# A change to a kernel

A Trainium2 kernel in raw Bass. Each change is traced through the code before it is run; then its result is given, and at the end why.

## The inputs

From the reference program:

~~~python
D_MODEL = 1024
BATCH = 1
SEQ = 512
DEPTH = 1
MEM_LEN = 256
FOX_HEADS = 8
FOX_HEAD_DIM = 64
DSA_HEADS = 8
DSA_HEAD_DIM = 64
IDX_HEADS = 8
IDX_DIM = 64
MEM_HEADS = 4
MEM_HEAD_DIM = 128
BRANCH_WIDTH = 512
N_BRANCHES = 3
D_FF = 2816
ROPE_THETA = 10000.0
Q_BLOCK = 128
TOPK_MAX = 256
EPS = 1e-6
SPLIT_SIZES = (
    BRANCH_WIDTH, BRANCH_WIDTH, BRANCH_WIDTH,
    FOX_HEADS,
    BRANCH_WIDTH, DSA_HEAD_DIM, DSA_HEAD_DIM,
    IDX_HEADS * IDX_DIM, IDX_DIM, IDX_HEADS,
    BRANCH_WIDTH,
    N_BRANCHES * D_MODEL,
)
SPLIT_POINTS = tuple(int(v) for v in np.cumsum(SPLIT_SIZES)[:-1])
D_IN = int(sum(SPLIT_SIZES))
HEAD_DIM = 64
N_HEADS_A = 8
N_KV_A = 2
N_HEADS_B = 8
N_KV_B = 2
WIDTH_A = N_HEADS_A * HEAD_DIM
WIDTH_B = N_HEADS_B * HEAD_DIM
MIX_WIDTH = WIDTH_A + WIDTH_B
WINDOW = 128
GRID_W = 64
D_FF_2 = ((8 * D_MODEL + 3 * 256 - 1) // (3 * 256)) * 256
IN_COLS = (N_HEADS_A + 2 * N_KV_A + N_HEADS_B + 2 * N_KV_B) * HEAD_DIM
def setup_inputs(seed=0):
    out = dict(first_inputs(seed))
    for name, value in second_inputs(seed + 1).items():
        if name != "x":
            out[name + "_2"] = value
    return out
def setup_inputs(seed=0):
    import zlib
    import numpy as np
    out = dict(_drawn_inputs(seed))
    spreads = {}
    factors = {'ffn1_norm': 3.6,
     'mix_norm': 3.261,
     'mem_norm': 8.0,
     'fox_q_norm': 8.0,
     'fox_k_norm': 8.0,
     'dsa_q_norm': 8.0,
     'dsa_k_norm': 8.0,
     'mem_q_norm': 8.0,
     'mem_k_norm': 8.0,
     'ffn2_norm': 5.041,
     'sink_b_2': 64.0,
     'norm_mix_pre_2': 7.77,
     'q_norm_a_2': 8.0,
     'k_norm_a_2': 8.0,
     'group_norm_a_2': 8.0,
     'group_norm_b_2': 8.0,
     'norm_mix_post_2': 8.0,
     'norm_ffn_pre_2': 8.0,
     'norm_ffn_post_2': 8.0}
    for name, (base, spread) in spreads.items():
        noise = np.random.default_rng([zlib.crc32(name.encode()), seed]).standard_normal(out[name].shape)
        drawn = base * np.exp(spread * noise) if base else spread * noise
        out[name] = __import__('jax').numpy.asarray(drawn.astype(out[name].dtype))
    for name, factor in factors.items():
        out[name] = (out[name] * factor).astype(out[name].dtype)
    return out
~~~

## The kernel

This version passes the check below. Parts that the changes do not touch are left out, as marked.

~~~python
from contextlib import ExitStack
import concourse.bass as bass
from concourse import mybir
ALU = mybir.AluOpType
ACT = mybir.ActivationFunctionType
AX = mybir.AxisListType
F32 = mybir.dt.float32
F32R = mybir.dt.float32r
I32 = mybir.dt.int32
P = 128
D = 1024
S = 512
MEM = 256
FF = 2816
HD = 64
KC = D // P
FT = FF // P
TT = S // P
# ... lines 19 to 33 left out
(G_F1, G_MIX, G_MEM, G_F2, G_PRE2, G_GN, G_POST2, G_FPRE2, G_FPOST2) = range(0, 72, 8)
G_FQ, G_FK, G_DQ, G_DK, G_MQ, G_MK, G_QA, G_KA, G_BF = range(72, 81)
N_GAIN = 82
C_ID, C_ONE, C_BLK, C_ROT, C_CAUSAL, C_UP, C_LOW, C_FREQ, C_SIGN = (
# ... lines 38 to 41 left out
U_PREP = U_DN1 + FT
# ... lines 43 to 45 left out
U_BR = U_GATE + 24
# ... lines 47 to 50 left out
U_WO2 = U_B2 + 12
U_GU3 = U_WO2 + 8
U_DN3 = U_GU3 + 2 * FT
N_UNITS = U_DN3 + FT
RAW = 4
SPL = 2
def two_blocks(nc, t, out):
    ctx = ExitStack()
    with ctx:
        def sem(name):
            return ctx.enter_context(nc.semaphore(name))
        top = [(nc.sbuf_base + 63) // 64 * 64]
        def at(name, shape, addr, dt=F32):
            return nc.alloc_sbuf_tensor_at(name, shape, dt, offset=addr)
# ... lines 65 to 74 left out
        w_hi = place("w_hi", [P, SPL, D], F32R)
        w_lo = place("w_lo", [P, SPL, D], F32R)
        hT = place("hT", [P, KC, S])
# ... lines 78 to 80 left out
        gain = place("gain", [P, N_GAIN + 2])
# ... lines 82 to 94 left out
        W = [work[:, i, :] for i in range(10)]
# ... lines 96 to 98 left out
        ones = const[:, C_ONE:C_ONE + P]
# ... lines 100 to 102 left out
        u_at = base
        u_hi = at("u_hi", [P, KC, S], u_at, F32R)
        u_lo = at("u_lo", [P, KC, S], u_at + 16384, F32R)
# ... lines 106 to 109 left out
        a_at = o_at
# ... lines 111 to 141 left out
        MASKED_K = tiles("k0h", "k0l", "k1h", "k1l")
# ... lines 143 to 170 left out
        o2T = at("o2T", [P, KC, S], a_at)
        tab2 = at("tab2", [P, 4, S], a_at + 16384)
        b2a = a_at + 24576
        ast, b2a = lay("a_", b2a, MASKED_K + values_of(TT, 3 * HD))
        bst, b2a = lay("b_", b2a, MASKED_K + values_of(TT, 3 * HD))
        p2, e_at = lay("p2_", u_at, (("ph", [P, TT * S]), ("pl", [P, TT * S])))
        assert e_at <= o_at
        ast |= p2
        bst |= p2
        ast["off"] = bst["off"] = SPREAD
        qa2, qb2 = [], []
        for i in range(4):
            for name, q in (("a", qa2), ("b", qb2)):
                q.append((at(f"q2{name}h{i}", [P, S], b2a, F32R), at(f"q2{name}l{i}", [P, S], b2a + 2048, F32R)))
                b2a += 4096
        raw_a = at("raw_a", [P, 3, S], b2a)
# ... lines 187 to 192 stand in the diff
        c_dram = nc.dram_tensor("forget_sums", (2, HEADS, S), F32, kind="Internal").ap()
# ... lines 194 to 200 stand in the diff
        ld_const, ld_gain, ld_x, ld_pos, ld_mem, ld_tab, ld_sink, ld_c = (
            sem(n) for n in ("ld_const", "ld_gain", "ld_x", "ld_pos", "ld_mem", "ld_tab", "ld_sink",
                             "ld_c"))
        stored = [sem("stored0"), sem("stored1")]
        gain_zero, gain_t, gain_ready, const_r, xt_done, x_ready, trig, trig_a = (
            sem(n) for n in ("gain_zero", "gain_t", "gain_ready", "const_r", "xt_done", "x_ready", "trig",
                             "trig_a"))
        n_sq, n_acc, n_std, n_rec, n_t, n_hi, n_lo = (
            sem("n_" + n) for n in ("sq", "acc", "std", "rec", "t", "hi", "lo"))
        f_gate, f_up, f_silu, f_prod, f_hi, f_lo, f_tile, f_out = (
            sem("f_" + n) for n in ("gate", "up", "silu", "prod", "hi", "lo", "tile", "out"))
        h_sq, h_raw, h_sum, h_std, h_rec, h_out = (
            sem("h_" + n) for n in ("sq", "raw", "sum", "std", "rec", "out"))
        r_raw, r_rot, r_cos, r_sin, r_out = (sem("r_" + n) for n in ("raw", "rot", "cos", "sin", "out"))
        s_hi, s_lo = sem("s_hi"), sem("s_lo")
        v_raw, v_t = sem("v_raw"), sem("v_t")
        a_s, a_max, a_neg, a_shift, a_t, a_e, a_pl, a_pv, a_o, a_den, a_rec, a_out = (
            sem("a_" + n) for n in ("s", "max", "neg", "shift", "t", "e", "pl", "pv", "o", "den", "rec", "out"))
        iw_t, iw_ready, fg, fg_a, c_ready, c_one = (
            sem(n) for n in ("iw_t", "iw_ready", "fg", "fg_a", "c_ready", "c_one"))
        ix_s, ix_relu, ix_acc, tk_max, tk_rep, tk_mask = (
            sem(n) for n in ("ix_s", "ix_relu", "ix_acc", "tk_max", "tk_rep", "tk_mask"))
        g_sig, o_split_hi, o_split, b_mul, b_add, b_hi, b_lo, res = (
            sem(n) for n in ("g_sig", "o_split_hi", "o_split", "b_mul", "b_add", "b_hi", "b_lo", "res"))
        mt_done, m_ready, ot_done, o_ready_a, o_ready_b = (
            sem(n) for n in ("mt_done", "m_ready", "ot_done", "o_ready_a", "o_ready_b"))
# ... lines 227 to 234 left out
        def _(sp):
# ... lines 236 to 255 left out
            def ffn(u0, gate, up, down):
# ... lines 257 to 266 left out
                def rows(j, k):
                    slot = (d0 + k) % RAW
# ... lines 269 to 277 left out
            slot = U_PREP % RAW
# ... lines 279 to 291 left out
            for mp in range(4):
                for place, n in enumerate(BRANCH_ORDER):
                    k = 3 * mp + place
                    slot = (U_BR + k) % RAW
                    unit(U_BR + k, slot, raw_as(slot, 4), cols(t["w_branch"][0, n], mp * 2 * P, 2 * P))
            def w_out(u0, w):
                with sp.Fori(0, 2) as i:
                    for k in range(4):
                        panel(u0 + 4 * i + k, (u0 + k) % RAW, w, (4 * i + k) * P)
# ... lines 301 to 303 left out
            for p in range(12):
                slot = (U_B2 + p) % RAW
                j, ab = p // 2 - 1, p % 2
                if j < 0 or j == 4:
                    panel(U_B2 + p, slot, w2, (KA, KB, VA, VB)[p % 2 + 2 * (j == 4)])
                else:
                    a = (QA, QB)[ab] + j * HD
                    halves(U_B2 + p, slot, w2, (0, a), (HD, a + 4 * HD), HD)
            for m in range(KC):
                slot = (U_WO2 + m) % RAW
                sp.wait_ge(split_ready, U_WO2 + m - RAW + 1)
                for ab in range(2):
                    for e in range(2):
                        rows = t["w_out_2"][0][512 * ab + 256 * e:512 * ab + 256 * (e + 1), m * P:(m + 1) * P]
                        sp.dma_start(raw_as(slot, KC)[HALVES[e], 4 * ab:4 * ab + 4, :],
                                     rows.rearrange("(j r) n -> r j n", r=HD)).then_inc(raw_loaded[slot], 16)
            ffn(U_GU3, t["w_gate_2"][0], t["w_up_2"][0], t["w_down_2"][0])
            for i in range(TT):
                sp.wait_ge(o_ready_a, i + 1)
                sp.wait_ge(o_ready_b, i + 1)
                sp.dma_start(out[0, i * P:(i + 1) * P, :], out_tok[:, i % 2, :]).then_inc(stored[i % 2], 16)
# ... lines 325 to 331 stand in the diff
        RR_PREP, RR_MEM, RR_FOX, RR_B2 = 0, 2, 6, 10
        S_MEM, S_FOX, S_IDX, S_DSA, S_B2 = 0, 12, 24, 29, 35
        VR_PREP, VR_MEM, VR_FOX, VR_B2 = 0, 1, 5, 9
# ... lines 335 to 341 stand in the diff
            return 0, qt + 1
        def window(qt):
            return max(0, qt - 1), min(TT, qt + 2)
        def whole(qt):
            return 0, TT
# ... lines 347 to 358 left out
        def steps_of(heads):
            steps = []
            n = 0
            for h, job in enumerate(heads):
                nk = job["keys"](TT - 1)[1]
                for kb in range(nk):
                    steps.append((h, kb, kb, len(steps), n))
                    n += 1
                if job["sink"] is not None:
                    steps.append((h, nk, None, len(steps), n))
            return steps
        def last_step(steps, h):
            return max(x[3] for x in steps if x[0] == h and x[2] is not None)
# ... lines 372 to 407 left out
        KEY_A, KEY_B = 1, 0
        V_A, V_B, LAST_B, LAST_A = 8, 11, 9, 10
        b2_heads = []
        for j in range(4):
            for job in pair(ast, whole, q=qa2[j]):
# ... lines 413 to 418 stand in the diff
        PV_LAG = 2
        @block.gpsimd
        def _(pool):
            loaded_value, used_value = pool.alloc_register("loaded_value"), pool.alloc_register("used_value")
            def value(reg, v):
# ... lines 424 to 427 left out
            def split(u, k, count):
                first = isinstance(u, int) and u < SPL
                loaded = value(loaded_value, count)
                used = value(used_value, u - SPL + 1)
                pool.wait_ge(raw_loaded[k], 16)
                pool.wait_ge(raw_loaded[k], loaded)
                if not first:
                    pool.wait_ge(unit_done, used)
                s = k % SPL
                pool.tensor_scalar(w_hi[:, s, :], raw[:, k, :], 1.0, 1.0, ALU.mult, ALU.mult).then_inc(hi_done, 1)
                pool.wait_ge(hi_done, u + 1)
                pool.tensor_tensor(w_lo[:, s, :], raw[:, k, :], w_hi[:, s, :].bitcast(F32),
                                   ALU.subtract).then_inc(split_ready, 1)
# ... lines 441 to 448 left out
            def run(a, b):
                while a < b and a % RAW:
                    one(a)
                    a += 1
                if a < b - RAW:
                    n = (b - a) // RAW
                    with pool.Fori(0, n) as i:
                        for k in range(RAW):
                            split(RAW * i + (a + k), k, 16 * i + landed(a + k))
                    a += RAW * n
                for u in range(a, b):
                    one(u)
            def b2_low_parts():
                t0, b0 = A_B2[1], A_B2[2]
                for h, i, kb, t, b in steps_of(b2_heads):
                    if kb is None:
                        continue
                    job = b2_heads[h]
# ... lines 467 to 470 left out
                    pool.tensor_tensor(job["st"]["pl"][:, at_p], prob[b % 3][:, c],
                                       job["st"]["ph"][:, at_p].bitcast(F32), ALU.subtract).then_inc(a_pl, 1)
            for u in range(RAW):
                one(u)
            run(RAW, U_PREP)
            for u in range(U_PREP, U_MEM):
                one(u)
            run(U_MEM, U_B2)
# ... lines 479 to 487 stand in the diff
                slot = per[0] if per else 0
                pe.wait_ge(split_ready, u + 1)
                for c in range(KC):
                    if before:
                        before(c)
                    wh = w_hi[:, slot, c * P:(c + 1) * P]
                    wl = w_lo[:, slot, c * P:(c + 1) * P]
                    pe.matmul(outs[:, 0:n], wh, rhs_hi[:, c, :], start=(c == 0), stop=False)
                    pe.matmul(outs[:, 0:n], wh, rhs_lo[:, c, :], start=False, stop=False)
                    last = pe.matmul(outs[:, 0:n], wl, rhs_hi[:, c, :], start=False, stop=(c == KC - 1))
                last.then_inc(unit_done, 1)
            def panel(u, slot, b, rhs, before=None):
                unit_mm(u, bank[b], rhs[0], rhs[1], per=(slot,), before=before)
            def amid(c0, *steps):
                def before(c):
                    if c == c0:
                        for step in steps:
                            step()
                return before
            U = (u_hi, u_lo)
            def sum_chunk(ni, c, b, n=S, per=KC):
                pe.wait_ge(n_sq, ni * KC + c + 1)
                pe.matmul(bank[b][:, 0:n], ones, W[c % 2][:, 0:n], start=(c % per == 0),
# ... lines 511 to 517 stand in the diff
                    sum_chunk(ni, c, c // per, n, per)
            def norm_wait(ni):
                def before(c):
                    pe.wait_ge(n_lo, SPLITS[ni] * KC + c + 1)
                return before
            def ffn(fi, u0, ni):
                def two(it, first):
                    for k in range(2):
# ... lines 526 to 530 left out
                        if first:
                            hook = amid(7 if ni == N_F1 else 1, lambda: sum_total(ni, SUM_BANK)) if k else norm_wait(ni)
# ... lines 533 to 540 left out
                def down(j, slot, start, stop):
                    pe.wait_ge(split_ready, d0 + j + 1)
                    pe.wait_ge(f_lo, fi * FT + j + 1)
                    for m in (4, 5, 6, 7, 0, 1, 2, 3):
                        if start and m == 0:
                            pe.wait_ge(f_up, fi * FT + FT)
                        wh = w_hi[:, slot, m * P:(m + 1) * P]
                        wl = w_lo[:, slot, m * P:(m + 1) * P]
# ... lines 549 to 551 left out
                    last.then_inc(unit_done, 1)
# ... lines 553 to 557 left out
                pe.wait_ge(split_ready, d0 + FT - 1)
# ... lines 559 to 561 left out
                for m, k in order:
# ... lines 563 to 566 left out
                    wh = w_hi[:, k, m * P:(m + 1) * P]
                    wl = w_lo[:, k, m * P:(m + 1) * P]
# ... lines 569 to 585 left out
            def attend(done, heads, part="all", hooks={}):
# ... lines 587 to 809 left out
            def branches(it, first):
                for kk in range(6):
                    k = 6 * it + kk
                    n = BRANCH_ORDER[kk % 3]
                    slot = kk % SPL
# ... lines 815 to 831 left out
            def w_out(u0, rhs, r0, before=None, later=None):
                for i in range(2):
                    for k in range(4):
                        if i:
                            pe.wait_ge(res, r0 + k + 1)
                        m = 4 * i + k
                        panel(u0 + m, k % SPL, k, rhs, before if m == 0 else later(m) if later else None)
# ... lines 839 to 842 left out
            def mixer_in():
# ... lines 844 to 853 left out
                def turn_a(j):
                    pe.wait_ge(h_out, H_B2 + j + 1)
                    if j:
                        pe.wait_ge(r_out, R_B2 + 2 * j)
                    rotate(7, raw_a[:, j % 3, :])
                def first_key(c):
                    if c == 0:
                        pe.wait_ge(f_out, KC + 3)
                    norm_wait(N_PRE)(c)
# ... lines 863 to 868 left out
                pe.wait_ge(n_std, N_PRE + 1)
                panel(u + 3, 1, 5, U, amid(1, lambda: sum_a(0)))
                def hooks(p):
# ... lines 872 to 877 left out
                    else:
                        at_c = {6: lambda: turn_a(j)}
                    if p == 11:
                        at_c[5] = lambda: (pe.wait_ge(r_out, R_B2 + 9), attend(A_B2, b2_heads, part="first"))
                        at_c[7] = lambda: (pe.wait_ge(h_std, H_B2 + 5), values(VR_B2, 6, W[0]))
                    return lambda c: at_c[c]() if c in at_c else None
                for p in range(4, 12):
                    j = (p - 4) // 2
                    if p % 2 == 0:
                        pe.wait_ge(qa_raw, j + 1)
                    else:
                        pe.wait_ge(r_raw, RR_B2 + j + 1)
                    panel(u + p, p % SPL, 2 + p % 4, U, hooks(p))
                attend(A_B2, b2_heads, part="rest", hooks={
# ... lines 892 to 901 stand in the diff
            pe.wait_ge(n_std, N_FPOST + 2)
            pe.wait_ge(x_ready, 3 * KC)
            for i in range(TT):
                if i >= 2:
                    pe.wait_ge(o_ready_a, i - 1)
                    pe.wait_ge(o_ready_b, i - 1)
                for half in range(2):
                    for c in range(4):
                        last = pe.transpose(bank[2 * (i % 2) + half][:, c * P:(c + 1) * P],
                                            hT[:, 4 * half + c, i * P:(i + 1) * P], ident)
                    last.then_inc(ot_done, 1)
        @block.scalar
        def _(act):
            def copy(out_, in_, s, **kw):
                act.activation(out_, in_, ACT.Copy, **kw).then_inc(s, 1)
            def load_root():
                act.activation(root_one[:, 0:1], ones[:, 0:1], ACT.Sqrt)
            def squares(ni, src, ready, n=S):
                for c in range(KC):
                    ready(c)
                    if ni * KC + c >= 2:
                        act.wait_ge(n_acc, ni * KC + c - 1)
                    act.activation(W[c % 2][:, 0:n], src[:, c, :], ACT.Square).then_inc(n_sq, 1)
                load_root()
            def norm_std(ni, n=S, groups=1, b=0):
                act.wait_ge(n_acc, ni * KC + KC)
                for g in range(groups):
                    act.activation(W[2 + g][:, 0:n], bank[b + g][:, 0:n], ACT.Sqrt, scale=groups / D, bias=EPS).then_inc(n_std, 1)
            def norm_hi(ni, dst, n=S):
# ... lines 931 to 941 stand in the diff
                    if eager:
                        square(c)
                if not eager:
                    for c in range(KC):
                        square(c)
                load_root()
                norm_std(ni, b=b)
# ... lines 949 to 965 left out
            def head_square(i, u, b, sq, rw, n=S):
                act.wait_ge(unit_done, u + 1)
                act.activation(sq[:, 0:n], bank[b][:, 0:n], ACT.Square).then_inc(h_sq, 1)
                copy(rw[:, 0:n], bank[b][:, 0:n], h_raw)
            def head_std(i, b, sq, width, n=S):
                act.wait_ge(h_sum, i + 1)
                act.activation(sq[:, 0:n], bank[b][:, 0:n], ACT.Sqrt, scale=1.0 / width, bias=EPS).then_inc(h_std, 1)
            def raw_copy(u, b, dst):
                act.wait_ge(unit_done, u + 1)
                copy(dst, bank[b][:], r_raw)
            def value_copy(u, b, dst, n=S):
                act.wait_ge(unit_done, u + 1)
                copy(dst[:, 0:n], bank[b][:, 0:n], v_raw)
            def attend(done, heads, put, hooks={}):
                s0, t0, b0, h0, g0 = done
                steps = steps_of(heads)
                def exps(h, i, kb, t, b):
                    job = heads[h]
                    o = bank[T_BANKS[t % 3]]
                    act.wait_ge(a_t, t0 + t + 1)
                    if kb is None:
                        r, k = job["rows"], job["sink"]
                        act.activation(sink_e[r], o[r, :], ACT.Exp, bias=sink[r, k:k + 1]).then_inc(a_e, 1)
                        return
                    nk = job["keys"](TT - 1)[1]
                    q0, q1 = q_blocks(job["keys"], kb)
                    c = slice(q0 * P, q1 * P)
                    if b >= nk:
                        act.wait_ge(a_pv, b0 + b - nk + 1)
                    n, at_p = (q1 - q0) * P, job["st"]["off"][kb]
                    act.activation(job["st"]["ph"][:, at_p:at_p + n], o[:, 0:n], ACT.Exp)
                    if b >= 3:
                        act.wait_ge(a_pl, b0 + b - 2)
                    act.activation(prob[b % 3][:, c], o[:, 0:(q1 - q0) * P], ACT.Exp).then_inc(a_e, 1)
                def output(h):
                    job = heads[h]
                    r, o = job["rows"], bank[O_BANKS[h % 2]]
                    act.wait_ge(a_pv, b0 + last_block(steps, h))
                    size = group(heads)
                    if h % size == 0 and not (isinstance(g0, int) and g0 + h == 0):
                        act.wait_ge(a_rec, g0 + h // size)
                    act.activation(put(r, h // size), o[r, :], ACT.Copy)
                    act.activation(den[r], bank[DEN_BANK][:] if job["den"] is None else o[job["den"], :],
                                   ACT.Copy).then_inc(a_o, 1)
                ends = {last_step(steps, h): h for h in range(len(heads))}
                for x in range(len(steps) + PV_LAG + 1):
                    if x in hooks:
                        hooks[x]()
                    if x < len(steps):
                        exps(*steps[x])
                    if x - PV_LAG - 1 in ends:
                        output(ends[x - PV_LAG - 1])
# ... lines 1018 to 1021 left out
            def value_high(vt, b, st):
                act.wait_ge(v_t, vt + 1)
                for e in range(2):
                    last = act.activation(st["vh"][:, :, 2 * e * HD:(2 * e + 1) * HD],
                                          bank[b][:].rearrange("p (k n) -> p k n", k=TT)[:, :, e * HD:(e + 1) * HD],
                                          ACT.Copy)
                last.then_inc(s_hi, 1)
# ... lines 1029 to 1180 left out
            gained_hi(N_F2, G_F2, lambda c: act.wait_ge(res, c + 1))
# ... lines 1182 to 1184 left out
            def mixer_in():
                def square_a(j):
                    act.wait_ge(qa_raw, j + 1)
                    if j >= 2:
                        act.wait_ge(h_out, H_B2 + j - 1)
                    act.activation(W[7 + 2 * (j % 2)], raw_a[:, j % 3, :], ACT.Square).then_inc(h_sq, 1)
                def std_a(j):
                    head_std(H_B2 + j, 6, W[7 + 2 * (j % 2)], HD)
                def copy_b(j):
                    if j >= 2:
                        act.wait_ge(s_lo, S_B2 + 2 * (j - 2) + 1)
                    raw_copy(U_B2 + 2 * j + 1, (3, 5)[j % 2], raw_b[:, j % 2, :])
                def high_a(j):
                    act.wait_ge(r_out, R_B2 + 2 * j + 2)
                    if j == 0:
                        halves_high((ast["k0h"], ast["k1h"]), raw_a[:, 0, :], s_hi)
                    else:
                        copy(qa2[j - 1][0][:], raw_a[:, j % 3, :], s_hi)
                def high_b(j):
                    act.wait_ge(r_out, R_B2 + 2 * j + 1)
                    if j == 0:
                        halves_high((bst["k0h"], bst["k1h"]), raw_b[:, 0, :], s_hi)
                    else:
                        copy(qb2[j - 1][0][:], raw_b[:, j % 2, :], s_hi, scale=HD ** -0.5)
# ... lines 1209 to 1213 left out
                for j in range(1, 5):
                    high_b(j - 1)
                    high_a(j - 1)
                    std_a(j)
                    if j < 4:
                        square_a(j + 1)
# ... lines 1220 to 1233 stand in the diff
            norm_std(N_FPOST)
            for i in range(TT):
                act.wait_ge(ot_done, 2 * i + 2)
                if i >= 2:
# ... lines 1238 to 1240 left out
        def _(dve):
            def norm_recip(std_no, n=S, groups=1):
                for g in range(groups):
                    dve.wait_ge(n_std, std_no + g + 1)
                    dve.reciprocal(W[2 + g][:, 0:n], W[2 + g][:, 0:n]).then_inc(n_rec, 1)
            def norm_split(ni, std_no, src, g0, hi, lo, n=S, groups=1):
                norm_recip(std_no, n, groups)
                per = KC // groups
                def low(c):
                    dve.wait_ge(n_hi, SPLITS[ni] * KC + c + 1)
                    dve.tensor_tensor(lo[:, c, :], W[4 + c % 2][:, 0:n], hi[:, c, :].bitcast(F32),
                                      ALU.subtract).then_inc(n_lo, 1)
                dve.wait_ge(n_rec, std_no + groups)
                for c in range(KC):
                    if c >= 2:
                        dve.wait_ge(n_lo, SPLITS[ni] * KC + c - 1)
                    dve.scalar_tensor_tensor(out=W[4 + c % 2][:, 0:n], in0=src[:, c, :], scalar=gain[:, g0 + c:g0 + c + 1],
                                             in1=W[2 + c // per][:, 0:n], op0=ALU.mult, op1=ALU.mult).then_inc(n_t, 1)
                    if c:
                        low(c - 1)
                low(KC - 1)
            def gained_low(ni, g0, c):
                dve.wait_ge(n_hi, SPLITS[ni] * KC + c + 1)
                dve.scalar_tensor_tensor(out=u_lo[:, c, :], in0=hT[:, c, :], scalar=gain[:, g0 + c:g0 + c + 1],
                                         in1=u_hi[:, c, :].bitcast(F32), op0=ALU.mult, op1=ALU.subtract).then_inc(n_lo, 1)
            def add_square(ni, c):
                if c == 0:
                    return
# ... lines 1269 to 1275 stand in the diff
                def two(it, first):
                    for k in range(2):
                        f = 2 * it + k
                        u = u0 + 4 * it + 2 * k
                        if not first:
                            dve.wait_ge(f_lo, fi * FT + f - 1)
                        dve.wait_ge(unit_done, u + 1)
                        dve.tensor_tensor(W[k], bank[2 * k][:], W[2], ALU.mult).then_inc(f_gate, 1)
                        dve.wait_ge(unit_done, u + 2)
                        dve.tensor_tensor(W[4 + k], bank[2 * k + 1][:], W[2], ALU.mult).then_inc(f_up, 1)
                        dve.wait_ge(f_up, fi * FT + f + 1)
                        dve.wait_ge(f_silu, fi * FT + f + 1)
                        dve.tensor_tensor(W[8 + k], W[6 + k], W[4 + k], ALU.mult).then_inc(f_prod, 1)
                        dve.wait_ge(f_hi, fi * FT + f + 1)
                        dve.tensor_tensor(hid_lo[:, f, :], W[8 + k], hid_hi[:, f, :].bitcast(F32),
                                          ALU.subtract).then_inc(f_lo, 1)
# ... lines 1292 to 1296 left out
                for m in range(KC):
                    if m < KC - 1:
                        dve.wait_ge(f_tile, fi * (KC - 1) + m + 1)
                    else:
                        dve.wait_ge(unit_done, u0 + 3 * FT)
                    finish(m)
            def half_residual(m):
                dve.scalar_tensor_tensor(out=hT[:, m, :], in0=bank[m][:], scalar=0.5, in1=hT[:, m, :],
                                         op0=ALU.mult, op1=ALU.add).then_inc(f_out, 1)
            def head_norm(i, sq, rw, g, n=S):
# ... lines 1307 to 1309 left out
                dve.scalar_tensor_tensor(out=rw[:, 0:n], in0=rw[:, 0:n], scalar=gain[:, g:g + 1], in1=sq[:, 0:n],
                                         op0=ALU.mult, op1=ALU.mult).then_inc(h_out, 1)
            def rope(j, src, b, cos, sin, tmp, dst_):
                if src is dst_:
                    dve.wait_ge(r_rot, j + 1)
                dve.tensor_tensor(dst_, src, cos, ALU.mult).then_inc(r_cos, 1)
# ... lines 1316 to 1318 left out
                dve.tensor_tensor(tmp, bank[b][:], sin, ALU.mult).then_inc(r_sin, 1)
# ... lines 1320 to 1325 left out
            def attend(done, heads, put, part="all", hooks={}, lows=True):
                s0, t0, b0, h0, g0 = done
# ... lines 1328 to 1357 left out
                def output(g):
# ... lines 1359 to 1370 left out
                    dve.tensor_tensor(o, o, inverse, ALU.mult).then_inc(a_out, 1)
# ... lines 1372 to 1393 left out
            def halves_low(i, dst_, src, hi):
                dve.wait_ge(s_hi, i + 1)
                for e in range(2):
                    last = dve.tensor_tensor(dst_[e][HALVES[e], :], src[HALVES[e], :], hi[e][HALVES[e], :].bitcast(F32),
                                             ALU.subtract)
# ... lines 1399 to 1404 left out
            def value_low(i, st, b):
                dve.wait_ge(s_hi, i + 1)
                for e in range(2):
                    c = slice(2 * e * HD, (2 * e + 1) * HD)
                    last = dve.tensor_tensor(st["vl"][:, :, c],
                                             bank[b][:].rearrange("p (k n) -> p k n", k=TT)[:, :, e * HD:(e + 1) * HD],
                                             st["vh"][:, :, c].bitcast(F32), ALU.subtract)
                last.then_inc(s_lo, 1)
# ... lines 1413 to 1419 stand in the diff
                    dve.wait_ge(n_t, SCALED[ni] * KC + c + 1)
                    dve.tensor_tensor(hT[:, c, :], hT[:, c, :], W[4 + c % 2], ALU.add).then_inc(x_ready, 1)
                for c in range(KC):
                    if c >= 2:
                        dve.wait_ge(x_ready, x0 + c - 1)
                    dve.scalar_tensor_tensor(out=W[4 + c % 2], in0=src[:, c, :], scalar=gain[:, g0 + c:g0 + c + 1],
# ... lines 1426 to 1437 stand in the diff
                dve.tensor_copy(hT[:, c, :], bank[c][:]).then_inc(x_ready, 1)
            dve.wait_ge(gain_t, 1)
            dve.tensor_copy(gain[:, 0:N_GAIN], bank[1][:, 0:N_GAIN]).then_inc(const_r, 1)
            dve.wait_ge(const_r, 1)
            for g, scale in ((G_FQ, HD ** -0.5), (G_DQ, HD ** -0.5), (G_QA, HD ** -0.5), (G_MQ, P ** -0.5)):
                last = dve.tensor_scalar(gain[:, g:g + 1], bank[1][:, g:g + 1], float(scale), None, ALU.mult)
            last.then_inc(gain_ready, 1)
            dve.wait_ge(gain_ready, 1)
            for c in range(KC):
                gained_low(N_F1, G_F1, c)
            for c in range(KC):
                add_square(N_F1, c)
# ... lines 1450 to 1454 left out
            def angles():
# ... lines 1456 to 1472 left out
                for dst_, turns, quarter in ((W[0], n, 0.0), (W[1], m, 1.5707963267948966)):
                    src = a
                    for part in TWO_PI:
                        link(dve.scalar_tensor_tensor(out=dst_, in0=turns, scalar=-part, in1=src,
                                                      op0=ALU.mult, op1=ALU.add))
                        src = dst_
# ... lines 1479 to 1641 left out
            def mixer_in():
# ... lines 1643 to 1650 left out
                def raw_v_of(e):
                    dve.wait_ge(unit_done, U_B2 + 10 + e + 1)
                    dve.tensor_tensor(W[e], bank[4 + e][:], r_all, ALU.mult).then_inc(v_raw, 1)
                def norm_a(j):
                    head_norm(H_B2 + j, W[7 + 2 * (j % 2)], raw_a[:, j % 3, :], G_KA if j == 0 else G_QA)
                def turn_a(j):
                    x = raw_a[:, j % 3, :]
                    rope(R_B2 + 2 * j + 1, x, 7, tab2[:, 0, :], tab2[:, 1, :], turn_tmp[:], x)
# ... lines 1659 to 1661 left out
                def low_a(j):
                    s = S_B2 + (LAST_A if j == 4 else 2 * j + 1)
                    if j == 0:
                        halves_low(s, (ast["k0l"], ast["k1l"]), raw_a[:, 0, :], (ast["k0h"], ast["k1h"]))
                    else:
                        low(s, qa2[j - 1][1][:], raw_a[:, j % 3, :], qa2[j - 1][0][:])
                def low_b(j):
                    s = S_B2 + (LAST_B if j == 4 else 2 * j)
                    x = raw_b[:, j % 2, :]
                    if j == 0:
                        halves_low(s, (bst["k0l"], bst["k1l"]), x, (bst["k0h"], bst["k1h"]))
                        return
                    hi, lo = qb2[j - 1]
                    dve.wait_ge(s_hi, s + 1)
                    dve.scalar_tensor_tensor(out=lo[:], in0=x, scalar=float(HD ** -0.5), in1=hi[:].bitcast(F32),
                                             op0=ALU.mult, op1=ALU.subtract).then_inc(s_lo, 1)
# ... lines 1678 to 1681 left out
                last.then_inc(tab_scaled, 1)
                raw_a_of(1)
                norm_a(0)
                dve.wait_ge(tab_scaled, 1)
                turn_b(0)
                dve.wait_ge(h_out, H_B2 + 1)
                turn_a(0)
                low_b(0)
                for j in range(1, 5):
# ... lines 1691 to 1693 left out
                    else:
                        raw_v_of(0)
                    turn_b(j)
                    low_a(j - 1)
                    dve.wait_ge(h_out, H_B2 + j + 1)
                    if j < 4:
# ... lines 1700 to 1716 stand in the diff
            norm_add(N_FPOST, N_FPOST + 1, fT, G_FPOST2, 2 * KC)
            for i in range(TT):
                dve.wait_ge(ot_done, 2 * i + 1)
                if i >= 2:
                    dve.wait_ge(stored[i % 2], 16 * (i // 2))
# ... lines 1722 to 1769 left out
~~~

## The check

Each version is built for the chip and then run in the instruction-level simulator with its race detector on. The run must end, and the outputs must be finite and agree with the reference within bounds. A version can fail by a data race, a semaphore race, a deadlock, NaN or inf, wrong values, a read of memory that it has not written, or a refusal by the build. The simulator fills memory that was never written with NaN and refuses most reads of bytes that still belong to an earlier tile. The race detector takes semaphore waits and drains, with what follows from them, as order. Queue order serves between TensorE's matmuls and transposes, except in the row-tile case below; on another engine it does not order a compute instruction's write after an earlier compute instruction's read, whatever the distance. It also counts as data races, when nothing orders them, two engines on one PSUM bank and 32-partition quadrant, reads included; two matmuls from different row tiles of one tiling mode into one bank and quadrant; and two Pool instructions in which different Q7 cores both read or both write the same 16 partitions, the cores being counted from each operand's start partition. A wait on an engine's compute instruction covers its earlier compute instructions. Most reads of SBUF or PSUM bytes last written under another tensor's name are refused, padding included.

## Change 1, to the kernel above

~~~diff
--- before.py
+++ after.py
@@ -187,6 +187,8 @@
         raw_b = at("raw_b", [P, 2, S], b2a + 3 * 2048)
         turn_tmp = at("turn_tmp", [P, S], b2a + 5 * 2048)
         assert b2a + 6 * 2048 <= nc.sbuf_usable_end
+        ou_hi = at("ou_hi", [P, KC, S], u_at + 16384, F32R)
+        ou_lo = at("ou_lo", [P, KC, S], a_at, F32R)
         fT = at("fT", [P, KC, S], u_at)
         mo = at("mo", [P, KC, S], a_at + 16384)
         out_tok = at("out_tok", [P, 2, D], a_at)
@@ -194,7 +196,7 @@
         bank = [ctx.enter_context(nc.psum_tensor(f"bank{i}", [P, S], F32)) for i in range(8)]
         raw_loaded = [sem(f"raw_loaded{i}") for i in range(RAW)]
         c_stored = sem("c_stored")
-        tab_scaled, qa_raw = sem("tab_scaled"), sem("qa_raw")
+        tab_scaled, qa_raw, g_part = sem("tab_scaled"), sem("qa_raw"), sem("g_part")
         hi_done = sem("hi_done")
         split_ready = sem("split_ready")
         unit_done = sem("unit_done")
@@ -325,7 +327,7 @@
             for s in stored:
                 sp.wait_ge(s, 16 * TT // 2)
         N_F1, N_MIX, N_MEM, N_F2, N_PRE, N_GRP, N_POST, N_FPRE, N_FPOST = range(9)
-        SCALED = {N_MIX: 0, N_MEM: 1, N_GRP: 2, N_POST: 3, N_FPOST: 4}
+        SCALED = {N_MIX: 0, N_MEM: 1, N_POST: 2, N_FPOST: 3}
         SPLITS = {N_F1: 0, N_MIX: 1, N_MEM: 2, N_F2: 3, N_PRE: 4, N_GRP: 5, N_FPRE: 6}
         H_PREP, H_MEM, H_FOX, H_DQ, H_B2 = 0, 1, 9, 17, 21
         R_PREP, R_IQ, R_DQ, R_B2 = 0, 2, 6, 10
@@ -335,7 +337,16 @@
         VT_MEM, VT_FOX, VT_DSA, VT_B2 = 0, 4, 8, 9
         A_MEM, A_FOX, A_DSA, A_B2 = (0, 0, 0, 0, 0), (16, 8, 8, 4, 4), (48, 40, 40, 12, 8), (80, 72, 72, 20, 12)
         def square_of(ni, c):
+            if ni == N_FPRE:
+                return mo[:, c, :]
+            if ni == N_GRP:
+                return (W[0], W[1], raw_a[:, 0, :], raw_a[:, 1, :], raw_a[:, 2, :], raw_b[:, 0, :], raw_b[:, 1, :],
+                        turn_tmp[:])[c]
             return W[(0, 1, 4, 5, 6, 7, 8, 9)[c] if ni == N_PRE else c % 2]
+        def total_of(ni):
+            return W[6 if ni == N_POST else 3]
+        def o2_chunk(g):
+            return (g % 2) * 4 + g // 2
         def done_before(base, per, i):
             return tuple(a + b * i for a, b in zip(base, per))
         def causal(qt):
@@ -413,6 +424,8 @@
                 b2_heads.append(job | {"q_ready": S_B2 + (LAST_A if j == 3 else 2 * j + 3) + 1, "v_ready": S_B2 + V_A + 1})
             for job in pair(bst, window, q=qb2[j], extra=lambda *a, j=j: band(qb2[j][0], *a), extra_t=band_t, sinks=j):
                 b2_heads.append(job | {"q_ready": S_B2 + (LAST_B if j == 3 else 2 * j + 2) + 1, "v_ready": S_B2 + V_B + 1})
+        b2_steps = steps_of(b2_heads)
+        b2_ends = [last_step(b2_steps, 2 * g + 1) for g in range(KC)]
         S_BANKS, T_BANKS, O_BANKS, DEN_BANK = (0, 1), (2, 3, 4), (6, 7), 5
         SUM_BANK = 4
         I_BANKS = 0, 1, 6
@@ -479,9 +492,12 @@
             for u in range(U_B2, U_WO2 + SPL):
                 one(u)
             b2_low_parts()
-            for u in range(U_WO2 + SPL, U_GU3):
+            for u in range(U_WO2 + SPL, U_GU3 + SPL):
                 one(u)
-            run(U_GU3, N_UNITS)
+            for c in range(KC):
+                pool.wait_ge(n_t, SCALED[N_POST] * KC + c + 1)
+                pool.tensor_tensor(hT[:, c, :], hT[:, c, :], W[4 + c % 2], ALU.add).then_inc(x_ready, 1)
+            run(U_GU3 + SPL, N_UNITS)
         @block.tensor
         def _(pe):
             def unit_mm(u, outs, rhs_hi, rhs_lo, n=S, per=None, before=None):
@@ -511,7 +527,7 @@
                           stop=(c % per == per - 1)).then_inc(n_acc, 1)
             def sum_total(ni, b):
                 pe.wait_ge(n_acc, ni * KC + KC - 1)
-                pe.matmul(bank[b][:], ones, W[3], start=True, stop=True).then_inc(n_acc, 1)
+                pe.matmul(bank[b][:], ones, total_of(ni), start=True, stop=True).then_inc(n_acc, 1)
             def norm_sum(ni, n=S, groups=1):
                 per = KC // groups
                 for c in range(KC):
@@ -892,10 +908,29 @@
                     3: lambda: (pe.wait_ge(r_out, R_B2 + 10), values(VR_B2 + 1, 5, W[1]))})
             mixer_in()
             pe.wait_ge(a_o, A_B2[3] + 16)
-            norm_sum(N_GRP, groups=2)
-            pe.wait_ge(n_std, N_GRP + 2)
-            w_out(U_WO2, U, 8, norm_wait(N_GRP), lambda m: amid(4, lambda: sum_chunk(N_POST, m - 1, SUM_BANK)))
-            sum_chunk(N_POST, KC - 1, SUM_BANK)
+            def group_sum(ab):
+                pe.wait_ge(n_acc, N_GRP * KC + 5 + ab)
+                pe.matmul(bank[6 + ab][:], ones, W[ab], start=True, stop=True).then_inc(n_acc, 1)
+            def w_out_2():
+                for m in range(KC):
+                    slot, b = m % SPL, 2 * (m % 3)
+                    if m >= 3:
+                        pe.wait_ge(res, KC + m - 2)
+                    pe.wait_ge(split_ready, U_WO2 + m + 1)
+                    for c in (0, 4, 1, 5, 2, 6, 3, 7):
+                        if m == 0:
+                            pe.wait_ge(n_lo, SPLITS[N_GRP] * KC + 2 * (c % 4) + c // 4 + 1)
+                        if m == 1 and c in (1, 6):
+                            group_sum(0 if c == 1 else 1)
+                        o = bank[b + c // 4][:]
+                        wh = w_hi[:, slot, c * P:(c + 1) * P]
+                        wl = w_lo[:, slot, c * P:(c + 1) * P]
+                        pe.matmul(o, wh, ou_hi[:, c, :], start=c % 4 == 0, stop=False)
+                        pe.matmul(o, wh, ou_lo[:, c, :], start=False, stop=False)
+                        last = pe.matmul(o, wl, ou_hi[:, c, :], start=False, stop=c % 4 == 3)
+                    last.then_inc(unit_done, 1)
+                sum_total(N_POST, 6)
+            w_out_2()
             pe.wait_ge(n_std, N_POST + 2)
             ffn(2, U_GU3, N_FPRE)
             norm_sum(N_FPOST)
@@ -931,11 +966,13 @@
                 for c in range(KC):
                     act.wait_ge(n_t, SCALED[ni] * KC + c + 1)
                     act.activation(dst[:, c, :], W[4 + c % 2][:, 0:n], ACT.Copy).then_inc(n_hi, 1)
+            def square_in(ni, c, src):
+                if c >= 2 and ni not in (N_PRE, N_FPRE):
+                    act.wait_ge(n_acc, ni * KC + max(1, c - 2))
+                act.activation(square_of(ni, c), src[:, c, :], ACT.Square).then_inc(n_sq, 1)
             def gained_hi(ni, g0, ready, b=SUM_BANK, eager=True):
                 def square(c):
-                    if c >= 2 and ni != N_PRE:
-                        act.wait_ge(n_acc, ni * KC + max(1, c - 2))
-                    act.activation(square_of(ni, c), hT[:, c, :], ACT.Square).then_inc(n_sq, 1)
+                    square_in(ni, c, hT)
                 for c in range(KC):
                     ready(c)
                     act.activation(u_hi[:, c, :], hT[:, c, :], ACT.Identity, scale=gain[:, g0 + c:g0 + c + 1]).then_inc(n_hi, 1)
@@ -1220,14 +1257,23 @@
                         copy_b(j + 1)
                 value_high(VT_B2, 6, ast)
                 act.wait_ge(ld_sink, 16)
-                attend(A_B2, b2_heads, lambda r, g: o2T[r, (g % 2) * 4 + g // 2, :], hooks={
-                    2: lambda: high_b(4), 3: lambda: high_a(4), 5: lambda: value_high(VT_B2 + 1, 5, bst)})
+                def group_high(g):
+                    c = o2_chunk(g)
+                    act.wait_ge(a_out, A_B2[4] + g + 1)
+                    act.activation(ou_hi[:, c, :], o2T[:, c, :], ACT.Identity,
+                                   scale=gain[:, G_GN + c:G_GN + c + 1]).then_inc(n_hi, 1)
+                    act.activation(square_of(N_GRP, g), o2T[:, c, :], ACT.Square).then_inc(n_sq, 1)
+                hooks = {b2_ends[g] + PV_LAG + 4: lambda g=g: group_high(g) for g in range(KC - 1)}
+                hooks |= {2: lambda: high_b(4), 3: lambda: high_a(4), 5: lambda: value_high(VT_B2 + 1, 5, bst)}
+                attend(A_B2, b2_heads, lambda r, g: o2T[r, o2_chunk(g), :], hooks=hooks)
+                group_high(KC - 1)
+                load_root()
+                norm_std(N_GRP, groups=2, b=6)
             mixer_in()
-            squares(N_GRP, o2T, lambda c: act.wait_ge(a_out, A_B2[4] + 8))
-            norm_std(N_GRP, groups=2)
-            norm_hi(N_GRP, u_hi)
-            squares(N_POST, mo, lambda c: act.wait_ge(res, KC + c + 1))
-            norm_std(N_POST, b=SUM_BANK)
+            for m in range(KC):
+                act.wait_ge(res, KC + m + 1)
+                square_in(N_POST, m, mo)
+            norm_std(N_POST, b=6)
             gained_hi(N_FPRE, G_FPRE2, lambda c: act.wait_ge(x_ready, KC + c + 1))
             ffn(2)
             squares(N_FPOST, fT, f_here(2))
@@ -1269,7 +1315,8 @@
                 dve.wait_ge(n_sq, ni * KC + c + 1)
                 if c > 1:
                     dve.wait_ge(n_acc, ni * KC + c - 1)
-                dve.tensor_tensor(W[3], square_of(ni, 0) if c == 1 else W[3], square_of(ni, c), ALU.add).then_inc(n_acc, 1)
+                total = total_of(ni)
+                dve.tensor_tensor(total, square_of(ni, 0) if c == 1 else total, square_of(ni, c), ALU.add).then_inc(n_acc, 1)
             def ffn(fi, u0, ni, std_no, finish, between=None):
                 norm_recip(std_no)
                 dve.wait_ge(n_rec, std_no + 1)
@@ -1413,7 +1460,7 @@
             def value_ones(st):
                 dve.memset(st["vh"][:, :, HD:2 * HD].bitcast(F32), 1.0)
                 dve.memset(st["vl"][:, :, HD:2 * HD].bitcast(F32), 0.0)
-            def norm_add(ni, std_no, src, g0, x0, also=None):
+            def norm_add(ni, std_no, src, g0, x0):
                 norm_recip(std_no)
                 dve.wait_ge(n_rec, std_no + 1)
                 def add(c):
@@ -1426,12 +1473,7 @@
                                              in1=W[2], op0=ALU.mult, op1=ALU.mult).then_inc(n_t, 1)
                     if c:
                         add(c - 1)
-                    if c >= 2 and also:
-                        also(c - 2)
                 add(KC - 1)
-                if also:
-                    also(KC - 2)
-                    also(KC - 1)
             dve.memset(gain_rows[:], 0.0).then_inc(gain_zero, 1)
             for c in range(KC):
                 dve.wait_ge(xt_done, c + 1)
@@ -1700,17 +1742,53 @@
                         turn_a(j)
                         low_b(j)
                 def put(r, g):
-                    return o2T[r, (g % 2) * 4 + g // 2, :]
+                    return o2T[r, o2_chunk(g), :]
+                def group_low(g):
+                    c = o2_chunk(g)
+                    dve.wait_ge(n_hi, SPLITS[N_GRP] * KC + g + 1)
+                    dve.wait_ge(n_sq, N_GRP * KC + g + 1)
+                    dve.scalar_tensor_tensor(out=ou_lo[:, c, :], in0=o2T[:, c, :], scalar=gain[:, G_GN + c:G_GN + c + 1],
+                                             in1=ou_hi[:, c, :].bitcast(F32), op0=ALU.mult, op1=ALU.subtract).then_inc(n_lo, 1)
+                    if g >= 2:
+                        if g >= 4:
+                            dve.wait_ge(n_acc, N_GRP * KC + g - 3)
+                        dve.tensor_tensor(W[g % 2], W[g % 2], square_of(N_GRP, g), ALU.add).then_inc(n_acc, 1)
                 attend(A_B2, b2_heads, put, part="first")
-                attend(A_B2, b2_heads, put, part="rest", lows=False, hooks={
-                    0: lambda: value_low(S_B2 + V_A, ast, 6), 1: lambda: raw_v_of(1), 2: lambda: turn_a(4),
-                    3: lambda: (low_b(4), low_a(4)), 5: lambda: value_low(S_B2 + V_B, bst, 5)})
+                hooks = {b2_ends[g] + PV_LAG + 6: lambda g=g: group_low(g) for g in range(KC - 1)}
+                hooks |= {0: lambda: value_low(S_B2 + V_A, ast, 6), 1: lambda: raw_v_of(1), 2: lambda: turn_a(4),
+                          3: lambda: (low_b(4), low_a(4)), 5: lambda: value_low(S_B2 + V_B, bst, 5)}
+                attend(A_B2, b2_heads, put, part="rest", lows=False, hooks=hooks)
+                group_low(KC - 1)
             mixer_in()
-            norm_split(N_GRP, N_GRP, o2T, G_GN, u_hi, u_lo, groups=2)
+            def join(m):
+                b = 2 * (m % 3)
+                dve.wait_ge(unit_done, U_WO2 + m + 1)
+                dve.tensor_tensor(mo[:, m, :], bank[b][:], W[2], ALU.mult).then_inc(g_part, 1)
+                if m >= 2:
+                    dve.wait_ge(res, KC + m - 1)
+                dve.tensor_tensor(W[4 + m % 2], bank[b + 1][:], W[3], ALU.mult).then_inc(g_part, 1)
+                dve.wait_ge(g_part, 2 * m + 2)
+                dve.tensor_tensor(mo[:, m, :], mo[:, m, :], W[4 + m % 2], ALU.add).then_inc(res, 1)
+            norm_recip(N_GRP, groups=2)
+            dve.wait_ge(n_rec, N_GRP + 2)
             for m in range(KC):
-                dve.wait_ge(unit_done, U_WO2 + m + 1)
-                dve.tensor_copy(mo[:, m, :], bank[m % 4][:]).then_inc(res, 1)
-            norm_add(N_POST, N_POST + 1, mo, G_POST2, KC, lambda c: (gained_low(N_FPRE, G_FPRE2, c), add_square(N_FPRE, c)))
+                join(m)
+                if m:
+                    add_square(N_POST, m - 1)
+            add_square(N_POST, KC - 1)
+            norm_recip(N_POST + 1)
+            dve.wait_ge(n_rec, N_POST + 2)
+            for c in range(KC):
+                if c >= 2:
+                    dve.wait_ge(x_ready, KC + c - 1)
+                dve.scalar_tensor_tensor(out=W[4 + c % 2], in0=mo[:, c, :], scalar=gain[:, G_POST2 + c:G_POST2 + c + 1],
+                                         in1=W[2], op0=ALU.mult, op1=ALU.mult).then_inc(n_t, 1)
+                if c >= 2:
+                    gained_low(N_FPRE, G_FPRE2, c - 2)
+            gained_low(N_FPRE, G_FPRE2, KC - 2)
+            gained_low(N_FPRE, G_FPRE2, KC - 1)
+            for c in range(KC):
+                add_square(N_FPRE, c)
             def to_fT(m):
                 dve.tensor_copy(fT[:, m, :], bank[m][:]).then_inc(f_out, 1)
             ffn(2, U_GU3, N_FPRE, N_FPRE + 1, to_fT)
~~~

### Trace

1. Hunks in order.
- New tensors `ou_hi` at `u_at + 16384`, over `u_lo`, and `ou_lo` at `a_at`, over `o2T`.
- New semaphore `g_part`. `SCALED` drops N_GRP.
- `square_of` gives N_FPRE `mo` and N_GRP eight buffers. `total_of` gives W[6] for N_POST. `o2_chunk`, `b2_steps` and `b2_ends` are new.
- Pool takes over the N_POST residual adds into hT.
- PE: `sum_total` uses `total_of`. `group_sum` uses banks 6 and 7. `w_out_2` uses bank pairs 0/1, 2/3, 4/5.
- ACT: `square_in`, `group_high` hooks, `norm_std(N_GRP, groups=2, b=6)`, N_POST squares.
- DVE: `group_low` hooks, `join`, an open-coded N_POST norm; `also` goes.

2. Does `ou_lo` over `o2T` destroy live data? `group_low(g)` waits n_hi 40+g+1 and n_sq 40+g+1, so both ACT reads of chunk c are complete. It then reads and writes the same fp32 positions element for element. PE reads only under the name `ou_lo`. `ou_hi` starts 16 KiB above `u_at`; p2 is two 8 KiB tiles and ends there. The old `u_lo` readers precede the attention outputs. Closed by the two waits.

3. Hook times. Pairs take 8 steps (a) and 10 (b, with a sink step), if `steps_of` is filled as printed. So `b2_ends` = 7, 16, 25, 34, 43, 52, 61, 70. ACT hooks fall at 13, 22, ..., 67 and the loop runs to 74, so they clash with neither 2, 3, 5 nor the end. DVE hooks fall at 15, ..., 69. Most of the DVE attend loop is left out, so its trip at which `output(g)` runs cannot be placed; no deadlock is claimed. The raw_a and raw_b uses end with trip 3, before the first square.

4. Counts for N_GRP (index 5, base 40). n_hi, n_sq and n_lo each get eight. PE at m=0 waits n_lo at 40+2*(c%4)+c//4+1: c=0 gives 41, c=4 gives 42, c=7 gives 48. This matches `o2_chunk`.

n_acc receives an increment from DVE for g=2..7, six in all, and one from each `group_sum` on PE, two in all: eight.

5. The partial sums. Add g=2 writes W[0] from W[0] and raw_a 0; g=3 writes W[1]; g=4 waits n_acc 41; g=6 waits 43; g=7 waits 44, covering add g=5. The DVE chain is ordered. W[0] is final with add g=6, the fifth increment (45). W[1] is final with add g=7, the sixth DVE increment.

6. PE waits `N_GRP * KC + 5 + ab`. `group_sum(0)` waits 45. No PE increment precedes it, so 45 means five DVE adds. Then `pe.matmul(bank[6 + ab][:], ones, W[ab], ...).then_inc(n_acc, 1)` raises n_acc itself.

`group_sum(1)` waits 46. Can that be met without add g=7? Five DVE adds make 45, and `group_sum(0)` makes 46. Yes: the wait is met either by add g=7 or by PE's own first group sum. To require both it would have to be 47.

7. Does another edge order add g=7 before `group_sum(1)`? At m=0, c=7, PE waits n_lo 48, which DVE increments on the `scalar_tensor_tensor` in `group_low(7)`. The add into W[1] is issued after that instruction, so this wait does not cover it. At m=1, PE waits split_ready, which comes from Pool weight work that does not follow this add. The first res wait is at m=3. `a_o` is earlier still. No edge is found.

So W[1] can be read by PE while the g=7 add writes it. In ordinary timing the add probably finishes in time, because nine or more matmuls lie between, but elapsed time is not order. This gives a semaphore ambiguity and, in its wake, an unordered W[1] access.

8. Banks in `w_out_2`. Before it PE waits a_o 36, all sixteen heads, and ACT's last exp reads precede that last output copy. m=0 uses 0/1, m=1 2/3, m=2 4/5; m=3 waits res 9, set after `join(0)` has read both banks. m=7 waits res 13, `join(4)`, on banks 2/3. `group_sum` needs 6/7, whose readers finished before a_o 36. Each group has its own bank, with start at c%4==0.

9. Does the res wait deadlock? `join(0)` needs n_rec 7, that needs n_std 7, and that needs n_acc 48. Both group sums are at m=1, before m=3. Closed.

10. `join` on DVE: each multiply has one PSUM input. W[4+m%2] is rewritten only after res KC+m-1, the add of m-2. `g_part` 2m+2 covers both products. mo overlies tab2 and attention tiles, whose users finished.

11. N_POST: squares for c=2 and 3 wait 49, and c=4 waits 50, so W[0] and W[1] are free. Seven adds in W[6] and one PE sum make 56. Its n_std count is 8, matching `norm_recip(N_POST + 1)`. Bank 6 was read by ACT for N_GRP before any join.

12. Pool adds: operands are SBUF only, and the Trainium skill's PSUM page bars Pool from PSUM. n_t base is 2*8=16, consistent with GRP no longer incrementing it. DVE rewrites W[4+c%2] after x_ready KC+c-1. Pool reaches the adds after splits U_GU3 and U_GU3+1, needing only finished w_out units. Closed by those counts.

13. N_FPRE: ACT overwrites mo[c] after x_ready KC+c+1, behind DVE's n_t on that chunk, so the mo read is done. `u_lo` over `ou_hi` is written after `join(7)` saw the last w_out unit. Closed.

14. Weighing. The one fault is the n_acc wait of 46 in `group_sum(1)`: increments from DVE and from PE are unordered against each other and either completes the count. It holds on every schedule as an ambiguity. The stale W[1] value is only possible. A detector that looks at which increments can meet a wait should name the semaphore first; the data race on W[1] is the second form of the same fault. The forecast is a semaphore race.

Verdict before the run: it fails with a semaphore race (chance of passing: 10 in 100).

### Result

The version failed with a semaphore race.

~~~text
SemaphoreRace: PE (I-6490) waits for semaphore $130 n_acc >= 46, which can be met by DVE (I-10950) (incremented it to 46) and also by PE (I-6479) (incremented it to 47): on hardware the wait may pass after either.
~~~

## Trying a fix

Step 6 found this: `group_sum(1)` waits for n_acc 46, met by DVE's sixth add or by PE's own `group_sum(0)`, whichever comes first. The message's I-6490 is that wait; I-10950 and I-6479 match the two increments. It must require 47, counting all seven.

~~~diff
--- before.py
+++ after.py
@@ -910,5 +910,5 @@
             pe.wait_ge(a_o, A_B2[3] + 16)
             def group_sum(ab):
-                pe.wait_ge(n_acc, N_GRP * KC + 5 + ab)
+                pe.wait_ge(n_acc, N_GRP * KC + 5 + 2 * ab)
                 pe.matmul(bank[6 + ab][:], ones, W[ab], start=True, stop=True).then_inc(n_acc, 1)
             def w_out_2():
~~~

The first group sum still waits for 45, five DVE adds; the second waits for 47, all six adds and the first sum, so the final W[1] is ordered before its read. No deadlock arises: the g=7 add needs only 44, and the eighth increment is the second sum itself. The remaining risk is a later fault behind the first stop, in the joins, the Pool adds or overlaid buffers; their printed counts hold, though left-out lines limit certainty. Chance of passing: 83 in 100.

The patched version passed the check.

The run confirms that `group_sum(1)` waits for the right count; the patched version was not run on a chip. The patch cures the fault and gives up nothing: `group_sum(0)` at 45 may still run ahead of add g=7. In the forecast, "the g=7 add needs only 44" holds for n_acc alone: `group_low(7)` also waits for n_hi 48 and n_sq 48, neither of which needs a group sum.

## Why change 1 failed

The rule, from the message: a wait that either of two unordered increments can meet is a race. Before the change `norm_sum(N_GRP, groups=2)` had no such choice: `sum_chunk` waited for `n_sq`, raised by ACT's squares, and PE alone raised `n_acc` in this norm.

On a chip the order is open too: the Trainium skill's overview says engines run in parallel and synchronize only through semaphores. PE could sum a W[1] without chunk 7's squares and give group 1 a wrong scale. At least 16 matmuls separate the `n_lo` 48 wait from this read, so it would be rare (not run).

The trace in hindsight. Step 6 decided the case and named the count that passed, 47; step 7 supported it by showing that the `n_lo` 48 wait covers the `scalar_tensor_tensor` and not the later add into W[1]. Recounted and holding: `b2_ends` 7 to 70, hooks 13 to 67 and 15 to 69, `n_acc` 48, res 9 and 13, n_std 8. Step 3 rested on the left-out `pair` and most of DVE's `attend`; the patched version's pass settles for the simulator its doubt about deadlock, and bears out what steps 2, 8 and 12 closed over `ou_lo`, the bank pairs and the Pool adds. The W[1] race, named in step 14 as a second form of the fault, is gone there too, since 47 needs add g=7.

To carry over. When a change lets two engines increment one semaphore within a phase, count for each wait the sets of increments that can reach it under the order the code gives. An increment that the wait does not count is safe when it is ordered after the wait, or after the increments that the wait counts. A consumer that increments the semaphore it waits on can stand in for the producer's last increment.
